# A change to a kernel

A Trainium2 kernel in Tile. Each change is traced through the code before it is run; then its result is given, and at the end why.

## The inputs

From the reference program:

~~~python
D_MODEL = 1024
BATCH = 1
SEQ = 1024
DEPTH = 2
CTX_LEN = 256
GRID_W = 64
Q_BLOCK = 128
ROPE_THETA = 10000.0
NORM_EPS = 1e-6
N_MIXERS = 2
GQA_HEADS = 16
GQA_KV_HEADS = 4
GQA_GROUP = GQA_HEADS // GQA_KV_HEADS
GQA_HEAD_DIM = 64
GQA_WIDTH = GQA_HEADS * GQA_HEAD_DIM
GQA_KV_WIDTH = GQA_KV_HEADS * GQA_HEAD_DIM
GQA_IN_COLS = 2 * GQA_KV_WIDTH + 2 * GQA_WIDTH
GQA_CTX_COLS = 2 * GQA_KV_WIDTH
MLA_HEADS = 16
MLA_NOPE = 64
MLA_ROPE = 32
MLA_V = 64
MLA_Q_LORA = 384
MLA_KV_LORA = 256
MLA_WIDTH = MLA_HEADS * MLA_V
MLA_CTX_COLS = MLA_KV_LORA + MLA_ROPE
MLA_IN_COLS = MLA_CTX_COLS + MLA_Q_LORA + MLA_WIDTH
kernel_name = "hybrid_gqa_mla_diffusion_block"
_drawn_inputs = setup_inputs
def setup_inputs(seed: int = 0) -> dict:
    key = jax.random.key(seed)
    ks = jax.random.split(key, 24)
    D = D_MODEL
    return {
        "x": _normal(ks[0], (BATCH, SEQ, D), 1.0),
        "c": _normal(ks[1], (BATCH, D), 1.0),
        "ctx": _normal(ks[2], (BATCH, CTX_LEN, D), 1.0),
        "c_ctx": _normal(ks[3], (D,), 1.0),
        "l0_w_mod": _normal(ks[4], (D, 3 * D), 0.5 * D ** -0.5),
        "l0_b_mod": _normal(ks[5], (3 * D,), 0.01),
        "l0_norm": _gain(ks[6], D),
        "l0_w_in": _normal(ks[7], (D, GQA_IN_COLS), D ** -0.5),
        "l0_q_norm": _gain(ks[8], GQA_HEAD_DIM),
        "l0_k_norm": _gain(ks[9], GQA_HEAD_DIM),
        "l0_w_out": _normal(ks[10], (GQA_WIDTH, D), GQA_WIDTH ** -0.5),
        "l1_w_mod": _normal(ks[11], (D, 3 * D), 0.5 * D ** -0.5),
        "l1_b_mod": _normal(ks[12], (3 * D,), 0.01),
        "l1_norm": _gain(ks[13], D),
        "l1_w_in": _normal(ks[14], (D, MLA_IN_COLS), D ** -0.5),
        "l1_kv_a_norm": _gain(ks[15], MLA_KV_LORA),
        "l1_w_kv_b": _normal(ks[16], (MLA_KV_LORA, MLA_HEADS * (MLA_NOPE + MLA_V)), MLA_KV_LORA ** -0.5),
        "l1_q_a_norm": _gain(ks[17], MLA_Q_LORA),
        "l1_w_q_b": _normal(ks[18], (MLA_Q_LORA, MLA_HEADS * (MLA_NOPE + MLA_ROPE)), MLA_Q_LORA ** -0.5),
        "l1_q_norm": _gain(ks[19], MLA_NOPE + MLA_ROPE),
        "l1_k_nope_norm": _gain(ks[20], MLA_NOPE),
        "l1_k_rope_norm": _gain(ks[21], MLA_ROPE),
        "l1_w_out": _normal(ks[22], (MLA_WIDTH, D), MLA_WIDTH ** -0.5),
    }
def setup_inputs(seed=0):
    import zlib
    import numpy as np
    out = dict(_drawn_inputs(seed))
    spreads = {}
    factors = {'ctx': 8.0,
     'c_ctx': 3.369,
     'l0_b_mod': 8.0,
     'l0_norm': 8.0,
     'l0_q_norm': 8.0,
     'l0_k_norm': 8.0,
     'l1_b_mod': 8.0,
     'l1_norm': 8.0,
     'l1_kv_a_norm': 8.0,
     'l1_q_a_norm': 8.0,
     'l1_w_q_b': 4.025,
     'l1_q_norm': 8.0,
     'l1_k_nope_norm': 8.0,
     'l1_k_rope_norm': 21.726}
    for name, (base, spread) in spreads.items():
        noise = np.random.default_rng([zlib.crc32(name.encode()), seed]).standard_normal(out[name].shape)
        drawn = base * np.exp(spread * noise) if base else spread * noise
        out[name] = __import__('jax').numpy.asarray(drawn.astype(out[name].dtype))
    for name, factor in factors.items():
        out[name] = (out[name] * factor).astype(out[name].dtype)
    return out
~~~

## The kernel

This version passes the check below. Parts that the changes do not touch are left out, as marked.

~~~python
from contextlib import ExitStack
import numpy as np
import concourse.bass as bass
import concourse.tile as tile
from concourse import mybir
from concourse.masks import make_identity
from concourse._compat import with_exitstack
F32 = mybir.dt.float32
F32R = mybir.dt.float32r
BF16 = mybir.dt.bfloat16
AF = mybir.ActivationFunctionType
ALU = mybir.AluOpType
AX = mybir.AxisListType
PSUM = bass.MemoryType.PSUM
DRAM = bass.MemoryType.DRAM
P = 128
D = 1024
KT = D // P
NL = 1024
NC = 256
NT = NL + NC
TL = NL // P
TT = NT // P
EPS = 1e-6
def raw(ap):
    return ap.bitcast(F32)
@with_exitstack
def hybrid_kernel(ctx: ExitStack, tc: tile.TileContext, ins: dict, out: bass.AP):
# ... lines 29 to 32 left out
    const = ctx.enter_context(tc.tile_pool(name="const", bufs=1))
    dram = ctx.enter_context(tc.tile_pool(name="dram", bufs=1, space=DRAM))
    ring = ctx.enter_context(tc.tile_pool(name="ring", bufs=2))
    rawp = ctx.enter_context(tc.tile_pool(name="raw", bufs=3))
    sm_pool = ctx.enter_context(tc.tile_pool(name="sm", bufs=3))
    ident = const.tile([P, P], F32, name="ident")
    make_identity(nc, ident)
    mhalf = const.tile([P, 8], F32, name="mhalf")
    pool.memset(mhalf, -0.5)
    twos = const.tile([P, 32], F32, name="twos")
    pool.memset(twos, 2.0)
    x1d = dram.tile([NT, D], F32, name="x1d")
    gated = [dram.tile([2, D], F32, name=f"gated{i}") for i in range(2)]
    q0h = dram.tile([8, P, NT], F32, name="q0h")
    q0l = dram.tile([8, P, NT], F32, name="q0l")
    k0h = dram.tile([2, P, NT], F32, name="k0h")
    k0l = dram.tile([2, P, NT], F32, name="k0l")
    q1h = dram.tile([16, 96, NL], F32, name="q1h")
    q1l = dram.tile([16, 96, NL], F32, name="q1l")
    k1h = dram.tile([8, P, NT], F32, name="k1h")
    k1l = dram.tile([8, P, NT], F32, name="k1l")
    qad = dram.tile([2, 3, P, NL], F32, name="qad")
    kr1h = dram.tile([32, NT], F32, name="kr1h")
    kr1l = dram.tile([32, NT], F32, name="kr1l")
    vd = [dram.tile([n, TT, P, 256], F32, name=f"vd{n}") for n in (1, 4)]
    sgd = [dram.tile([8, P, NT], F32, name="sgd0"), dram.tile([8, P, NL], F32, name="sgd1")]
    od = [dram.tile([8, P, NT], F32, name="od0"), dram.tile([8, P, NL], F32, name="od1")]
    def in_order(engine):
        return tc.manual_schedule(engines={engine})
    def split(hi, lo, src):
        act.copy(hi, src)
        dve.tensor_sub(lo, src, raw(hi))
    def mm3(ps, lh, ll, rh, rl, ks, first=True, last=True, between=None):
        ks = list(ks)
        for i, k in enumerate(ks):
            pe.matmul(ps, lhsT=lh(k), rhs=rh(k), start=first and i == 0, stop=False)
            pe.matmul(ps, lhsT=lh(k), rhs=rl(k), start=False, stop=False)
            pe.matmul(ps, lhsT=ll(k), rhs=rh(k), start=False, stop=last and i == len(ks) - 1)
            if between is not None:
                between(i)
    def staged(items, *stages):
        items = list(items)
        held = {}
        for t in range(len(items) + len(stages) - 1):
            for j, stage in enumerate(stages):
                i = t - j
                if 0 <= i < len(items):
                    held[i] = stage(items[i], held.get(i))
    def later(item, held):
        return held
    def rstd_of(small, ss, n, tag):
        w = ss.shape[-1]
        ms = small.tile([P, w], F32, name=tag + "_ms", tag=tag + "_ms")
        dve.tensor_scalar(ms, ss, 1.0 / n, EPS, op0=ALU.mult, op1=ALU.add)
        rs = small.tile([P, w], F32, name=tag + "_rs", tag=tag + "_rs")
        pool.tensor_tensor(rs, ms, mhalf[:, :w], op=ALU.pow)
        return rs
    def ring_pair(dtype=F32R):
        a = ring.tile([P, 4096], dtype, name="wa", tag="wa")
        b = ring.tile([P, 4096], dtype, name="wb", tag="wb")
        return a, b
    lo_turn = [0]
    def sub_any(lo, a, b, share):
        lo_turn[0] += 1
        eng = dve if share and lo_turn[0] % share == 0 else pool
        eng.tensor_sub(lo, a, b)
    def load_weight(w, kt, c0, cols, share=2, slot=None, todo=None):
# ... lines 100 to 105 left out
        for k in range(0, kt, step):
            for c in range(0, cols, wid):
                n = min(step, kt - k)
                def piece(k=k, n=n, c=c):
                    r = rawp.tile([P, 1024], F32, name="wraw", tag="wraw")
                    rv = r[:, : n * wid].rearrange("p (k n) -> p k n", n=wid)
                    ks, cs = slice(k, k + n), slice(c, c + wid)
                    sp.dma_start(rv, src[:, ks, cs])
                    for j in range(n):
                        act.copy(wh[:, k + j, cs], rv[:, j, :])
                        sub_any(wl[:, k + j, cs], rv[:, j, :], raw(wh[:, k + j, cs]), share)
# ... lines 117 to 121 left out
    fold = const.tile([P, 2], F32, name="fold")
    colsT = const.tile([P, 2, 32], F32, name="colsT")
    A = [const.tile([P, KT, 2], F32, name=f"A{i}") for i in range(2)]
    Bv = [const.tile([P, KT, 2], F32, name=f"B{i}") for i in range(2)]
    def cond_setup(sb, ps):
        rows = sb.tile([P, 1024], F32, name="condrows", tag="xt")[:16, :P]
        sp.dma_start(rows[0:8, :], ins["c"][0].rearrange("(a p) -> a p", p=P))
        sp.dma_start(rows[8:16, :], ins["c_ctx"].rearrange("(a p) -> a p", p=P))
        dve.reduce_sum(fold, ident.rearrange("p (j i) -> p i j", j=4)[:, 0:2, :], axis=AX.X)
        t = ps.tile([P, 512], F32, name="tp", tag="tp")[:, :16]
        pe.transpose(t, rows, ident[:16, :16])
        th = const.tile([P, 16], F32, name="condth")
        act.activation(th, t, AF.Tanh, scale=0.5)
        u = const.tile([P, 16], F32, name="condu")
        dve.scalar_tensor_tensor(u, th, 1.0, t, op0=ALU.add, op1=ALU.mult)
        dve.tensor_scalar(s32[:, :, 0:2], u.rearrange("p (j k) -> p k j", k=KT), 0.5, None, op0=ALU.mult)
    def cols_setup(sb, ps):
        rows = sb.tile([P, 1024], F32, name="colrows", tag="xt")[:64, :P]
        for l in range(2):
            sp.dma_start(rows[32 * l:32 * l + 24, :], ins[f"l{l}_b_mod"].rearrange("(a p) -> a p", p=P))
            sp.dma_start(rows[32 * l + 24:32 * l + 32, :], ins[f"l{l}_norm"].rearrange("(a p) -> a p", p=P))
        t = ps.tile([P, 512], F32, name="tp", tag="tp")[:, :64]
        pe.transpose(t, rows, ident[:64, :64])
        dve.tensor_copy(colsT, t.rearrange("p (l j) -> p l j", l=2))
    def mod_sections(which, pool_of, bufs, rowp, ps_mod, ps_tp, lag):
        plan = {}
        at_step = 0
        for l, sec, half in which:
# ... lines 150 to 152 left out
            for k in range(KT):
                def load(k=k, st=st, w=w, c0=sec * D + half * 512):
                    st[k] = pool_of.tile([P, 512], F32, name="mraw", tag="mraw", bufs=bufs)
                    sp.dma_start(st[k], w[k * P:(k + 1) * P, c0:c0 + 512])
                plan.setdefault(at_step, []).append(load)
                at_step += 1
                if k % 4 == 3:
                    def mult(ks=range(k - 3, k + 1), st=st):
                        if ks[0] == 0:
                            st["pm"] = ps_mod.tile([P, 512], F32, name="pm", tag="pm")
                        for q in ks:
                            c = 32 * (q % 4)
                            pe.matmul(st["pm"][c:c + 32, :], lhsT=s32[:, q, :], rhs=st.pop(q), start=q < 4, stop=q >= 4)
                    plan.setdefault(at_step - 1 + lag, []).append(mult)
            def rows(st=st, half=half):
                st["row"] = rowp.tile([P, 512], F32, name="modrow", tag="w512")
                (act.copy if half else dve.tensor_copy)(st["row"], st["pm"])
            def end(st=st, l=l, sec=sec, half=half, cs=cs):
                if sec == 2:
                    brow = rowp.tile([P, 512], F32, name="modbrow", tag="w512")[:2, :]
# ... lines 173 to 175 left out
                    pg = ps_tp.tile([P, 512], F32, name="tp", tag="tp")[:2, :]
# ... lines 177 to 180 left out
                t = ps_tp.tile([P, 512], F32, name="tp", tag="tp")
                for k in range(KT // 2):
                    pe.matmul(t[:, 2 * k:2 * k + 2], lhsT=st["row"][:, k * P:(k + 1) * P], rhs=fold, start=True, stop=True)
                tv = t[:, :KT].rearrange("p (k j) -> p k j", j=2)
                k0 = 4 * half
                ks = slice(k0, k0 + 4)
                bias = colsT[:, l, 8 * sec + k0:8 * sec + k0 + 4].unsqueeze(2).broadcast_to([P, 4, 2])
                if sec == 0:
                    dve.tensor_tensor(Bv[l][:, ks, :], tv, bias, op=ALU.add)
                else:
                    nw = colsT[:, l, 24 + k0:24 + k0 + 4].unsqueeze(2).broadcast_to([P, 4, 2])
                    s1 = const.tile([P, 4, 2], F32, name="mods1", tag="mods1")
                    dve.tensor_tensor(s1, tv, bias, op=ALU.add)
                    dve.scalar_tensor_tensor(A[l][:, ks, :], s1, 1.0, nw, op0=ALU.add, op1=ALU.mult)
            last = at_step - 1 + lag
            plan.setdefault(last, []).append(rows)
            plan.setdefault(last + min(lag, 2), []).append(end)
        for t in range(max(plan) + 1):
            for fn in plan.get(t, ()):
                fn()
            yield
    def drain(gen):
        for _ in gen:
            pass
    def norm_rows(xt, small):
        junk = small.tile([P, D], BF16, name="junk", tag="junk", bufs=1)
        ss = small.tile([P, 1], F32, name="xss", tag="xss")
        act.activation(junk, xt, AF.Square, accum_out=ss)
        rs = rstd_of(small, ss, D, "x")
        dve.tensor_scalar(xt, xt, rs, None, op0=ALU.mult)
    def modulate(l, pair, xs, hT, ps_tp, tmpp, share=2, k2s=range(KT // 2)):
        cond = 1 if pair == 4 else 0
        hh, hl = hT[cond]
        cs = slice(0, 256) if cond else slice(pair * 256, pair * 256 + 256)
        for k2 in k2s:
            t = ps_tp.tile([P, 512], F32, name="tp", tag="tp")
            for kk in range(2):
                for j in range(2):
                    k = 2 * k2 + kk
                    pe.transpose(t[:, kk * 256 + j * P: kk * 256 + (j + 1) * P], xs[j][:, k * P:(k + 1) * P], ident)
            h = tmpp.tile([P, 512], F32, name="hmod", tag="w512")
            for kk in range(2):
                k = 2 * k2 + kk
                dve.tensor_scalar(h[:, kk * 256:(kk + 1) * 256], t[:, kk * 256:(kk + 1) * 256],
                                  A[l][:, k, cond:cond + 1], Bv[l][:, k, cond:cond + 1], op0=ALU.mult, op1=ALU.add)
            hv = h.rearrange("p (k n) -> p k n", k=2)
            hi = hh[:, 2 * k2:2 * k2 + 2, cs]
            act.copy(hi, hv)
            sub_any(hl[:, 2 * k2:2 * k2 + 2, cs], hv, raw(hi), share)
    def h_cols(hT, tt):
        hh, hl = hT[0 if tt < TL else 1]
        cs = slice((tt % TL) * P, (tt % TL + 1) * P)
        return (lambda k: hh[:, k, cs]), (lambda k: hl[:, k, cs])
    def alloc_hT(st, name, n):
        tiles = st.enter_context(tc.tile_pool(name=name, bufs=1, reuse_waits="tile"))
        return tiles.tile([P, KT, n], F32R, name="hh"), tiles.tile([P, KT, n], F32R, name="hl")
    def gate_slice(l, c, m, s0, n, w, hT, ps_mm, wk):
        hh, hl = hT[0 if s0 < NL else 1]
        hs = slice(s0 % NL, s0 % NL + n)
        ms = slice(m * P, (m + 1) * P)
        ps = ps_mm.tile([P, 512], F32, name="mm", tag="mm")
        mm3(ps[:, :n], lambda k: w[0][:, k, ms], lambda k: w[1][:, k, ms],
            lambda k: hh[:, k, hs], lambda k: hl[:, k, hs], range(KT))
        th = wk.tile([P, 512], F32, name="gth", tag="w512")
        act.activation(th[:, :n], ps[:, :n], AF.Tanh, scale=0.5)
        dve.scalar_tensor_tensor(th[:, :n], th[:, :n], 1.0, ps[:, :n], op0=ALU.add, op1=ALU.mult)
        sp.dma_start(sgd[l][4 * c + m, :, s0:s0 + n], th[:, :n])
    class Attention:
        def __init__(self, l, units, ops):
            self.l, self.units, self.ops = l, units, ops
            self.state = {}
            self.vcache = {}
            self.kcache = {}
            self.sm = sm_pool
            self.step = 0
            self.deferred = []
            self.started = 0
            self.done = 0
            self.todo = []
            self.spare = None
            self.chunks = []
            self.last_lat = [u for u in units if u["kind"] == "lat"][-1]
        def open_early(self, st):
            l = self.l
            self.kp = st.enter_context(tc.tile_pool(name=f"kp{l}", bufs=self.ops["kbufs"], side="right", reuse_waits="tile"))
            self.qp = st.enter_context(tc.tile_pool(name=f"qp{l}", bufs=self.ops["qbufs"], side="right", reuse_waits="tile"))
            self.ps_m = st.enter_context(tc.tile_pool(name=f"psm{l}", bufs=1, space=PSUM, side="right", reuse_waits="tile"))
        def open_late(self, st, stp):
            l = self.l
            self.op = st.enter_context(tc.tile_pool(name=f"op{l}", bufs=3 - l, reuse_waits="tile"))
            if not l:
                self.qp2 = stp.enter_context(tc.tile_pool(name="qp0b", bufs=1, reuse_waits="tile"))
            self.vp = stp.enter_context(tc.tile_pool(name=f"vp{l}", bufs=1 + l, reuse_waits="tile"))
            self.pp = stp.enter_context(tc.tile_pool(name=f"pp{l}", bufs=4, reuse_waits="tile"))
            self.ap = stp.enter_context(tc.tile_pool(name=f"ap{l}", bufs=2, reuse_waits="tile"))
            self.rd = st.enter_context(tc.tile_pool(name=f"rd{l}", bufs=4, space=DRAM))
            self.ps_s = stp.enter_context(tc.tile_pool(name=f"pss{l}", bufs=2, space=PSUM, reuse_waits="tile"))
            self.ps_o = stp.enter_context(tc.tile_pool(name=f"pso{l}", bufs=2, space=PSUM, reuse_waits="tile"))
        def load_v(self, u):
            key, w = u["vg"], self.ops["vw"]
            if key not in self.vcache:
                v = self.vp.tile([P, TT, w], F32, name="v", tag="v")
                c0 = key[1]
                sp.dma_start(v, vd[self.l][key[0]].rearrange("t p n -> p t n")[:, :, c0:c0 + w])
                self.vcache[key] = v
            return self.vcache[key]
        def do_max(self, u, step):
            s = self.state[id(u)]
            kind, i = step
            m = self.ps_m.tile([P, 1024], F32, name="mx", tag="mx")
            if kind == "lat":
                for n in range(2):
                    pe.matmul(m[:, n * 512:(n + 1) * 512], lhsT=s["mq"][:, i * P:(i + 1) * P],
                              rhs=s["mk"][:, n * 512:(n + 1) * 512], start=True, stop=True)
                dve.reduce_max(s["mA"][:, i:i + 1], m, axis=AX.X)
            else:
                for n in range(4):
                    q = 4 * i + n
                    pe.matmul(m[:, n * 256:(n + 1) * 256], lhsT=s["mq"][:, q * P:(q + 1) * P],
                              rhs=s["mk"][:, NL:NT], start=True, stop=True)
                dve.reduce_max(s["mB"][:, 4 * i:4 * i + 4], m.rearrange("p (a b) -> p a b", a=4), axis=AX.X)
        def do_shift(self, u):
            s = self.state[id(u)]
            parts = [s[m] for m in ("mA", "mB") if m in s]
            def turn():
                t = self.spare
                if t is None:
                    t = self.ps_m.tile([P, 1024], F32, name="mx", tag="mx")
                t = t[:8, 256:512]
                for i, m in enumerate(parts):
                    pe.transpose(t[:, i * P:(i + 1) * P], m, ident)
                r = self.sm.tile([8, P], F32R, name="crow", tag="crow")
                if len(parts) == 2:
                    dve.reduce_max(r, t.rearrange("p (a b) -> p b a", a=2), axis=AX.X)
                else:
                    dve.tensor_copy(r, t[:, :P])
                sp.dma_start(raw(s["crow"]), raw(r))
            self.later((2, turn))
        def start_unit(self):
            u = self.units[self.started]
            s = self.ops["load"](u, self)
            if u["kind"] == "lat":
                s["mA"] = self.sm.tile([P, 8], F32, name="mA", tag="mA")
            s["mB"] = self.sm.tile([P, 8], F32, name="mB", tag="mB")
            self.state[id(u)] = s
            if u["kind"] == "lat":
                self.todo += [(u, ("lat", i)) for i in range(8)]
            self.todo += [(u, ("ctx", 0)), (u, ("ctx", 1))]
            self.started += 1
        def maxima(self, upto, limit):
            while self.done < upto:
                if not self.todo and self.started < min(limit, len(self.units)):
                    self.start_unit()
                if not self.todo:
                    break
                u, m = self.todo.pop(0)
                self.done += 1
                self.do_max(u, m)
                if m == ("ctx", 1):
                    self.do_shift(u)
        def do_scores(self, u, kts):
            s = self.state[id(u)]
            p2 = self.pp.tile([P, 2, 1024], F32, name="p", tag="p")
            for a, kt in enumerate(kts):
                ps = self.ps_s.tile([P, 1024], F32, name="st", tag="st")
                prods = self.ops["scores"](s, kt)
                for j, (lh, rf) in enumerate(prods):
                    for n in range(2):
                        pe.matmul(ps[:, n * 512:(n + 1) * 512], lhsT=lh, rhs=rf(n),
                                  start=(j == 0), stop=(j == len(prods) - 1))
                act.activation(p2[:, a, :], ps, AF.Exp, scale=self.ops["scale"])
            self.add_up(u, kts, p2)
            return p2
        def add_up(self, u, kts, p2):
            s = self.state[id(u)]
            i = u["kts"].index(kts[0]) // 2
            end = len(u["kts"]) // 2 - 1
            both = [p2[:, a, :] for a in range(2)]
            parts = s.setdefault("parts", [])
            def add(b):
                a = s.get("sum")
                t = self.ap.tile([P, 1024], F32, name="acp", tag="acp") if len(parts) == 2 else a
                pool.tensor_add(t, a, b)
                s["sum"] = t
            def more(b):
                if not parts:
                    s["sum"] = b
                parts.append(b)
                if len(parts) > 1:
                    add(b)
            if i == end and u is self.last_lat and self.l:
                s["total"] = [s["sum"]] + both
                return
            if i in (7,):
                t = self.ap.tile([P, 1024], F32, name="acd", tag="acd")
                def chunk(n):
                    ns = slice(n * 512, n * 512 + 512)
                    dve.reduce_sum(t[:, ns], p2.rearrange("p a n -> p n a")[:, ns, :], axis=AX.X)
                self.chunks += [lambda: chunk(0), lambda: chunk(1)]
                s["acd"] = t
                return
            for b in both:
                more(b)
            if "acd" in s:
                more(s.pop("acd"))
            if i == end:
                s["total"] = [s["sum"]]
        def chunk(self):
            if self.chunks:
                self.chunks.pop(0)()
        def do_av(self, u, group, p2):
            s = self.state[id(u)]
            kts = u["kts"]
            if group[0] == kts[0]:
                s["av"] = self.ps_o.tile([P, 512], F32, name="av", tag="av")
                s["v"] = self.load_v(u)
            for a, kt in enumerate(group):
                for n in range(2):
                    pe.matmul(s["av"][64 * n:64 * n + 64, :], lhsT=s["v"][:, kt, u["vc"]:u["vc"] + 64],
                              rhs=p2[:, a, n * 512:(n + 1) * 512], start=kt == kts[0], stop=kt == kts[-1])
            if group[-1] == kts[-1]:
                self.finish(u)
                self.spare = s["av"]
        def later(self, *stages):
            for gap, fn in stages:
                self.deferred.append((self.step + gap, fn))
        def run_deferred(self, upto):
            due = sorted((d for d in self.deferred if d[0] <= upto), key=lambda d: d[0])
            self.deferred = [d for d in self.deferred if d[0] > upto]
            for d in due:
                d[1]()
        def finish(self, u):
            l, op, sm = self.l, self.op, self.sm
            s = self.state.pop(id(u))
            lat = u["kind"] == "lat"
            o = op.tile([P, 512], F32, name="os", tag="os")
            act.copy(o, s["av"])
            rb = op.tile([P, 512], F32, name="rb", tag="rb")
            sg = op.tile([P, 512], F32, name="sg", tag="sg")
            def parts(dst):
                if lat:
                    r = slice(64 * u["par"], 64 * u["par"] + 64)
                    return [(slice(64 * n, 64 * n + 64), dst[u["pair"], r, 512 * n:512 * n + 512], lambda t: t)
                            for n in range(2)]
                g = u["g"]
                return [(slice(0, P), dst[2 * g:2 * g + 2, :, NL:].rearrange("a p n -> p a n"),
                         lambda t: t.rearrange("p (a n) -> p a n", a=2))]
            for rows, src, view in parts(sgd[l]):
                sp.dma_start(view(sg[rows, :]), src)
            rrow = self.rd.tile([2, 512], F32, name="rrow", tag="rrow")
            cs = sm.tile([P, 8], F32, name="cs", tag="cs")
            def total_up():
                t = s["av"]
                for i, part in enumerate(s["total"]):
                    for q in range(4):
                        pe.matmul(t[32 * q:32 * q + 32, :256], lhsT=twos, rhs=part[:, q * 256:q * 256 + 256],
                                  start=i == 0, stop=i == len(s["total"]) - 1)
                act.copy(rb[:, :256], t[:, :256])
                for q in range(4):
                    sp.dma_start(cs[32 * q:32 * q + 32, :], rb[32 * q:32 * q + 1, :256])
            def invert():
                cr = sm.tile([P, 8], F32, name="cr", tag="cr")
                dve.reciprocal(cr, cs)
                sp.dma_start(rrow.rearrange("o (a b) -> (o a) b", b=8), cr)
            def spread():
                for n in range(2):
                    sp.dma_start(rb[64 * n:64 * n + 64, :], rrow[n:n + 1, :].broadcast_to([64, 512]))
            def scale():
                pool.tensor_mul(rb, rb, sg)
                pool.tensor_mul(o, o, rb)
            def store():
                for rows, dst, view in parts(od[l]):
                    sp.dma_start(dst, view(o[rows, :]))
            self.later((2, total_up), (4, invert), (6, spread), (8, scale), (10, store))
        def run(self, lead, ahead, extra, tail):
            held = []
            base = self.step
            pairs = [(t, u, u["kts"][i:i + 2]) for t, u in enumerate(self.units) for i in range(0, len(u["kts"]), 2)]
            with tc.manual_schedule(engines={mybir.EngineType.PE, mybir.EngineType.DVE}):
                for t, u, kts in pairs:
                    if kts[0] == u["kts"][0]:
                        for v in self.units[t:t + 2]:
                            self.load_v(v)
                        while self.started < min(t + 1 + ahead, len(self.units)):
                            self.start_unit()
                    self.maxima(self.step - base + 1 + lead, t + 1 + ahead)
                    self.chunk()
                    self.run_deferred(self.step)
                    if len(held) == 2:
                        self.do_av(*held.pop(0))
                    self.maxima(self.step - base + 2 + lead, t + 1 + ahead)
                    self.chunk()
                    held.append((u, kts, self.do_scores(u, kts)))
                    if extra and (self.step - base) % 4 == 2:
                        extra.pop(0)()
                    self.step += 2
                while self.chunks:
                    self.chunk()
                tail()
                for h in held:
                    self.do_av(*h)
                    self.run_deferred(self.step)
                    self.step += 2
            self.run_deferred(self.step)
        def flush(self):
            self.run_deferred(1 << 30)
    def fetch_o(l, tt, r, ks):
        cs = slice(tt * P, (tt + 1) * P)
        sp.dma_start(r.rearrange("p (k n) -> p k n", n=P)[:, ks, :], od[l][ks, :, cs].rearrange("k p n -> p k n"))
    def fetch_first(l, n):
        rs = [rawp.tile([P, D], F32, name="oraw", tag="wraw") for _ in range(n)]
        for tt, r in enumerate(rs):
            fetch_o(l, tt, r, slice(0, KT - 1))
        return rs
    def out_proj(l, ws, resid, sink, nt, op, xp, gp, ps_y, first, started, by_half):
        gb = {}
        together = len(first)
        def load(tt):
            oh = op.tile([P, KT, P], F32R, name="oh", tag="oh")
            ol = op.tile([P, KT, P], F32R, name="ol", tag="ol")
            xt = xp.tile([P, D], F32, name="xt", tag="xt")
            ys = [ps_y.tile([P, 512], F32, name="y", tag="mm") for _ in range(2)]
            return oh, ol, xt, ys
        def load_x(tt, t):
            cond = 0 if tt < TL else 1
            if cond not in gb:
                gb[cond] = gp.tile([P, D], F32, name="gb", tag="gb")
                sp.dma_start(gb[cond], gated[l][cond:cond + 1, :].broadcast_to([P, D]))
            sp.dma_start(t[2], resid(tt))
        def split_o(t, r, ks):
            oh, ol = t[:2]
            rv = r.rearrange("p (k n) -> p k n", n=P)[:, ks, :]
            act.copy(oh[:, ks, :], rv)
            dve.tensor_sub(ol[:, ks, :], rv, raw(oh[:, ks, :]))
        def mult(t, ks, first, last):
            oh, ol, xt, ys = t
            for n in range(2):
                wh, wl = ws[n]
                mm3(ys[n], lambda k: oh[:, k, :], lambda k: ol[:, k, :],
                    lambda k: wh[:, k, :], lambda k: wl[:, k, :], ks, first, last)
        def add(tt, t):
            oh, ol, xt, ys = t
            cond = 0 if tt < TL else 1
            for n in range(2):
                ns = slice(n * 512, (n + 1) * 512)
                yt = op.tile([P, 512], F32, name="yt", tag="yt")
                dve.tensor_mul(yt, ys[n], gb[cond][:, ns])
                (dve if n else pool).tensor_add(xt[:, ns], xt[:, ns], yt)
                if tt == nt - 1 and by_half:
                    sink(tt, xt, ns)
            if not (tt == nt - 1 and by_half):
                sink(tt, xt)
        ready = [load(tt) for tt in range(together)]
        for tt, t in enumerate(ready):
            split_o(t, first[tt], slice(0, KT - 1))
        started()
        for tt, t in enumerate(ready):
            fetch_o(l, tt, first[tt], slice(KT - 1, KT))
            split_o(t, first[tt], slice(KT - 1, KT))
        for tt, t in enumerate(ready):
            load_x(tt, t)
        for t in ready:
            mult(t, range(KT - 1), True, False)
        for tt in range(together):
            mult(ready[tt], range(KT - 1, KT), False, True)
            add(tt, ready[tt])
        for tt in range(together, nt):
            t = load(tt)
            r = rawp.tile([P, D], F32, name="oraw", tag="wraw")
            fetch_o(l, tt, r, slice(0, KT))
            split_o(t, r, slice(0, KT))
            load_x(tt, t)
            mult(t, range(KT), True, True)
            add(tt, t)
    w_in0 = ins["l0_w_in"]
    st0 = ExitStack()
    stP = ExitStack()
    ps_mm = stP.enter_context(tc.tile_pool(name="psmm0", bufs=3, space=PSUM, reuse_waits="tile"))
    stT = ExitStack()
    ps_tp = stT.enter_context(tc.tile_pool(name="pstp0", bufs=3, space=PSUM, reuse_waits="tile"))
    ps_mod = stT.enter_context(tc.tile_pool(name="psmod0", bufs=2, space=PSUM, reuse_waits="tile"))
    right = dict(side="right", reuse_waits="tile")
    s32 = stT.enter_context(tc.tile_pool(name="conds", bufs=1, **right)).tile([P, KT, 32], F32, name="s32")
    pool.memset(s32, 0.0)
    stR = ExitStack()
    xp = stR.enter_context(tc.tile_pool(name="xp0", bufs=4, **right))
    wk = stR.enter_context(tc.tile_pool(name="wk0", bufs=5, **right))
    small = stR.enter_context(tc.tile_pool(name="sml0", bufs=3, **right))
    xs_all = {}
    def load_pair(pair):
        xs_all[pair] = []
        for j in range(2):
            tt = 2 * pair + j
            xt = xp.tile([P, D], F32, name="xt", tag="xt")
            src = x_in[tt * P:(tt + 1) * P, :] if tt < TL else ctx_in[(tt - TL) * P:(tt - TL + 1) * P, :]
            sp.dma_start(xt, src)
            norm_rows(xt, small)
            xs_all[pair].append(xt)
    def proj_part(ps, tt, w, cols, ks, first, last, between=None):
        lh, ll = h_cols(hT, tt)
        mm3(ps[:, :cols], lh, ll, lambda k: w[0][:, k, :], lambda k: w[1][:, k, :], ks, first, last, between)
    lat = st0.enter_context(tc.tile_pool(name="hlat0", bufs=1, reuse_waits="tile"))
    hT = [(lat.tile([P, KT, NL], F32R, name="hh"), lat.tile([P, KT, NL], F32R, name="hl")), None]
    begun = {}
    with tc.tile_pool(name="modw", bufs=1, reuse_waits="tile") as mp:
# ... lines 586 to 600 left out
        for tt in range(2):
            begun[tt] = ps_mm.tile([P, 512], F32, name="mm", tag="mm")
# ... lines 603 to 605 left out
        begun[2] = ps_mm.tile([P, 512], F32, name="mm", tag="mm")
        proj_part(begun[2], 2, wkv, 512, range(4), True, False)
        drain(gen)
    cxt = st0.enter_context(tc.tile_pool(name="hctx0", bufs=1, reuse_waits="tile"))
    hT[1] = (cxt.tile([P, KT, NC], F32R, name="hhc"), cxt.tile([P, KT, NC], F32R, name="hlc"))
    for pair in range(2):
        modulate(0, pair, xs_all[pair], hT, ps_tp, wk, 1, range(2, 4))
    tab = stR.enter_context(tc.tile_pool(name="tab0", bufs=1, **right))
    sg2 = stR.enter_context(tc.tile_pool(name="stg0", bufs=2, **right))
    def rope_gain(nm, tp_):
        cw = tp_.tile([P, TL, 64], F32, name=f"cw_{nm}")
        sw = tp_.tile([P, TL, 64], F32, name=f"sw_{nm}")
        w = tp_.tile([P, 64], F32, name=f"w_{nm}")
# ... lines 619 to 630 left out
    def head_norm(ps, nh, tt, tabset):
        cw, sw, w = tabset
        n = nh * 64
        sq = wk.tile([P, 512], F32, name="sq", tag="w512")
        act.activation(sq[:, :n], ps, AF.Square)
        ss = small.tile([P, 8], F32, name="hss", tag="hss")
        dve.reduce_sum(ss[:, :nh], sq[:, :n].rearrange("p (h d) -> p h d", d=64), axis=AX.X)
        rs = rstd_of(small, ss[:, :nh], 64, f"h{nh}")
        pv = ps.rearrange("p (h d) -> p h d", d=64)
        t1 = wk.tile([P, 512], F32, name="t1", tag="w512")
        t1v = t1[:, :n].rearrange("p (h d) -> p h d", d=64)
        if tt < TL:
            dve.tensor_tensor(t1v, pv, cw[:, tt, :].unsqueeze(1).broadcast_to([P, nh, 64]), op=ALU.mult)
            t2 = wk.tile([P, 512], F32, name="t2", tag="w512")
# ... lines 645 to 655 left out
    def head_store(qn, nh, tt, dst_h, dst_l, pair0):
        tp = ps_tp.tile([P, 512], F32, name="tp", tag="tp")
        npair = nh // 2
        for j in range(npair):
            pe.transpose(tp[:, j * P:(j + 1) * P], qn[:, j * P:(j + 1) * P], ident)
        th = sg2.tile([P, 4, P], F32R, name="th", tag="th")
        tl = sg2.tile([P, 4, P], F32R, name="tl", tag="tl")
        split(th[:, :npair, :], tl[:, :npair, :], tp[:, :npair * P].rearrange("p (a n) -> p a n", n=P))
        cs = slice(tt * P, (tt + 1) * P)
        sp.dma_start(dst_h[pair0:pair0 + npair, :, cs].rearrange("a p n -> p a n"), raw(th[:, :npair, :]))
        sp.dma_start(dst_l[pair0:pair0 + npair, :, cs].rearrange("a p n -> p a n"), raw(tl[:, :npair, :]))
    def proj_tile(tt, w, cols, between=None):
        part = begun.pop(tt, None)
        ps = ps_mm.tile([P, 512], F32, name="mm", tag="mm") if part is None else part
        proj_part(ps, tt, w, cols, range(KT) if part is None else range(4, KT), part is None, True, between)
        return ps
    def kv_stage(tt, _):
        if tt % 2 == 0 and 2 <= tt and tt + 2 < TT:
            load_pair(tt // 2 + 1)
        ps = proj_tile(tt, wkv, 512)
        kn = head_norm(ps[:, :256], 4, tt, tabs["k"])
        v = wk.tile([P, 512], F32, name="v0", tag="w512")
        act.copy(v[:, :256], ps[:, 256:512])
        sp.dma_start(vd[0][0, tt], v[:, :256])
        if tt % 2 == 0 and 2 <= tt and tt + 2 < TT:
            modulate(0, tt // 2 + 1, xs_all[tt // 2 + 1], hT, ps_tp, wk)
        return kn
# ... lines 683 to 686 left out
    tabs["q"] = rope_gain("q", stR.enter_context(tc.tile_pool(name="tabq0", bufs=1, **right)))
    wk = stR.enter_context(tc.tile_pool(name="wk0q", bufs=6, **right))
    sg2 = stR.enter_context(tc.tile_pool(name="stg0q", bufs=2, **right))
    small = stR.enter_context(tc.tile_pool(name="sml0q", bufs=3, **right))
    mp = stR.enter_context(tc.tile_pool(name="modw2", bufs=1, **right))
    mods = mod_sections([(l, sec, n) for l, sec in ((0, 2), (1, 0), (1, 1), (1, 2)) for n in range(2)], mp, 8, wk,
                        ps_mod, ps_tp, 2)
    def q_chunk(c, w):
        def first(tt, _):
            ps = proj_tile(tt, w, 512, lambda k: k % 2 and (c or tt >= 3) and next(mods, None))
            return head_norm(ps, 8, tt, tabs["q"])
        staged(range(TT), first, lambda tt, qn: head_store(qn, 8, tt, q0h, q0l, 4 * c))
# ... lines 699 to 706 left out
    def l0_load(u, at):
# ... lines 708 to 711 left out
        if g not in at.kcache:
            KA = kp.tile([P, NT], F32R, name="KA", tag="KA")
            KB = kp.tile([65, NT], F32R, name="KB", tag="KB")
# ... lines 715 to 719 left out
        KA, KB = at.kcache[g]["KA"], at.kcache[g]["KB"]
        qp = at.qp if at.started % 4 < 3 else at.qp2
        QA = qp.tile([P, NL], F32R, name="QA", tag="QA")
        QB = qp.tile([65, NL], F32R, name="QB", tag="QB")
# ... lines 724 to 739 left out
    def l0_scores(s, kt):
        ks = slice(kt * P, (kt + 1) * P)
        return [(s["KA"][:, ks], lambda n: s["QA"][:, n * 512:(n + 1) * 512]),
                (s["KB"][:, ks], lambda n: s["QB"][:, n * 512:(n + 1) * 512])]
# ... lines 744 to 754 left out
    def gate_path(l, c, w, hT, nt, ps_mm, wk):
        for m in range(4):
            for s0 in range(0, nt, 512):
                gate_slice(l, c, m, s0, min(512, nt - s0), w, hT, ps_mm, wk)
    at = Attention(0, units, dict(scale=0.125, load=l0_load, scores=l0_scores, kbufs=2, qbufs=3, vw=256))
    stE = ExitStack()
    with tc.tile_pool(name="wkg0a", bufs=4, **right) as wkg:
# ... lines 762 to 764 left out
    with tc.tile_pool(name="wkg0b", bufs=2, **right) as wkg:
# ... lines 766 to 786 left out
    ps_mm = stP.enter_context(tc.tile_pool(name="psmm1", bufs=4, **rpsum))
    ps_tp = stT.enter_context(tc.tile_pool(name="pstp1", bufs=4, **rpsum))
    with ExitStack() as st:
        xp = st.enter_context(tc.tile_pool(name="xpp0", bufs=4, **right))
        gp = st.enter_context(tc.tile_pool(name="gp0", bufs=1, **right))
        wk = st.enter_context(tc.tile_pool(name="wk1a", bufs=3, **right))
        small = st.enter_context(tc.tile_pool(name="sml1a", bufs=3, **right))
        stO = ExitStack()
        op = stO.enter_context(tc.tile_pool(name="opp0", bufs=3, **right))
        hold = []
        hT1 = []
        def flush(upto):
            while len(hold) >= upto and hold:
                pair, xs = hold.pop(0)
                modulate(1, pair, xs, hT1, ps_tp, wk)
        xs_of = {}
        def sink0(tt, xt):
            if tt < TL:
                sp.dma_start(x1d[tt * P:(tt + 1) * P, :], xt)
            norm_rows(xt, small)
            xs_of.setdefault(tt // 2, []).append(xt)
            if tt % 2 == 0:
                flush(1)
            else:
                hold.append((tt // 2, xs_of[tt // 2]))
        def started0():
            at.flush()
            stL.close()
            hT1.append(alloc_hT(stl, "hlat1", NL))
        def resid0(tt):
            return x_in[tt * P:(tt + 1) * P, :] if tt < TL else ctx_in[(tt - TL) * P:(tt - TL + 1) * P, :]
# ... lines 818 to 822 left out
    def proj1(tt, w, cols):
        ps = ps_mm.tile([P, 512], F32, name="mm", tag="mm")
        lh, ll = h_cols(hT, tt)
        mm3(ps[:, :cols], lh, ll, lambda k: w[0][:, k, :], lambda k: w[1][:, k, :], range(KT))
        return ps
    def bcast(tab, name, n):
        t = tab.tile([P, n], F32, name="bc_" + name)
        sp.dma_start(t, ins[name].rearrange("(o d) -> o d", o=1).broadcast_to([P, n]))
        return t
    def rope_tables(tab):
        cosB = tab.tile([P, TL, 32], F32, name="cosB")
        sinB = tab.tile([P, TL, 32], F32, name="sinB")
        sp.dma_start(cosB, ins["rope_cos1"].rearrange("(t p) d -> p t d", p=P))
        sp.dma_start(sinB, ins["rope_sin1"].rearrange("(t p) d -> p t d", p=P))
        return cosB, sinB
    stQ = ExitStack()
    qtab = stQ.enter_context(tc.tile_pool(name="tab1b", bufs=1, **right))
# ... lines 840 to 842 left out
    with ExitStack() as st:
        tab = st.enter_context(tc.tile_pool(name="tab1a", bufs=1, **right))
        wk = st.enter_context(tc.tile_pool(name="wk1b", bufs=6, **right))
        sg2 = st.enter_context(tc.tile_pool(name="stg1a", bufs=2, **right))
        latp = st.enter_context(tc.tile_pool(name="latp1a", bufs=4, **right))
        small = st.enter_context(tc.tile_pool(name="sml1b", bufs=3, **right))
        w_kva = bcast(tab, "l1_kv_a_norm", 256)
        w_kr = bcast(tab, "l1_k_rope_norm", 32)
        w_kn = tab.tile([P, 1], F32, name="w_kn")
# ... lines 852 to 856 left out
        def kv_compress(tt, _):
            ps = proj1(tt, wkvr, 288)
            ss = small.tile([P, 2], F32, name="kvss", tag="kvss")
            sq = wk.tile([P, 512], F32, name="sq", tag="w512")
            act.activation(sq[:, :256], ps[:, :256], AF.Square, accum_out=ss[:, 0:1])
            act.activation(sq[:, 256:288], ps[:, 256:288], AF.Square, accum_out=ss[:, 1:2])
            ms = small.tile([P, 2], F32, name="kvms", tag="kvms")
            dve.tensor_scalar(ms[:, 0:1], ss[:, 0:1], 1.0 / 256, EPS, op0=ALU.mult, op1=ALU.add)
            dve.tensor_scalar(ms[:, 1:2], ss[:, 1:2], 1.0 / 32, EPS, op0=ALU.mult, op1=ALU.add)
            rs = small.tile([P, 2], F32, name="kvrs", tag="kvrs")
            pool.tensor_tensor(rs, ms, mhalf[:, :2], op=ALU.pow)
            kn = wk.tile([P, 512], F32, name="kvn", tag="w512")
            dve.scalar_tensor_tensor(kn[:, :256], ps[:, :256], rs[:, 0:1], w_kva, op0=ALU.mult, op1=ALU.mult)
            dve.scalar_tensor_tensor(kn[:, 256:288], ps[:, 256:288], rs[:, 1:2], w_kr, op0=ALU.mult, op1=ALU.mult)
            if tt < TL:
                r_ = kn[:, 256:288]
                t2 = small.tile([P, 2, 2, 8], F32, name="krt2", tag="krt2")
# ... lines 874 to 877 left out
                t3 = small.tile([P, 32], F32, name="krt3", tag="krt3")
# ... lines 879 to 881 left out
        def kv_latent(tt, kn):
            cs = slice(tt * P, (tt + 1) * P)
            tp = ps_tp.tile([P, 512], F32, name="tp", tag="tp")
# ... lines 885 to 887 left out
            kvh = latp.tile([P, 2, P], F32R, name="kvh", tag="lat_h")
            kvl = latp.tile([P, 2, P], F32R, name="kvl", tag="lat_l")
            split(kvh, kvl, tp[:, :256].rearrange("p (a n) -> p a n", a=2))
            a = small.tile([32, P], F32R, name="krh", tag="krh", bufs=2)
            b = small.tile([32, P], F32R, name="krl", tag="krl", bufs=2)
# ... lines 893 to 896 left out
        def scale_k(kn, psk, rs):
            dve.tensor_tensor(kn.rearrange("p (h d) -> p h d", d=64), psk.rearrange("p (h d) -> p h d", d=64),
                              rs.unsqueeze(2).broadcast_to([P, 8, 64]), op=ALU.mult)
        def kv_expand(tt, kv):
            kvh, kvl = kv
            held, todo = [], []
            for g2 in range(2):
                hs = slice(8 * g2, 8 * g2 + 8)
                psk = ps_mm.tile([P, 512], F32, name="mmk", tag="mm")
                mm3(psk, lambda k: kvh[:, k, :], lambda k: kvl[:, k, :],
                    lambda k: wkv_v[0][:, k, hs, 0, :], lambda k: wkv_v[1][:, k, hs, 0, :], range(2))
                psv = ps_mm.tile([P, 512], F32, name="mmv", tag="mm")
                mm3(psv, lambda k: kvh[:, k, :], lambda k: kvl[:, k, :],
                    lambda k: wkv_v[0][:, k, hs, 1, :], lambda k: wkv_v[1][:, k, hs, 1, :], range(2))
                sq = wk.tile([P, 512], F32, name="sq", tag="w512")
                act.activation(sq, psk, AF.Square)
                ss = small.tile([P, 8], F32, name="kss", tag="kss")
                dve.reduce_sum(ss, sq.rearrange("p (h d) -> p h d", d=64), axis=AX.X)
                rs = rstd_of(small, ss, 64, "kn")
                if g2:
                    scale_k(*todo[0])
                v = sg2.tile([P, 512], F32, name="v1", tag="v1")
                act.copy(v, psv)
                sp.dma_start(vd[1][2 * g2:2 * g2 + 2, tt].rearrange("g p n -> p g n"), v.rearrange("p (g n) -> p g n", g=2))
                kn = wk.tile([P, 512], F32, name="kn", tag="w512")
# ... lines 922 to 925 left out
        def kv_store(tt, held):
            cs = slice(tt * P, (tt + 1) * P)
            for g2 in range(2):
                kn = held[g2]
                tp = ps_tp.tile([P, 512], F32, name="tp", tag="tp")
                for j in range(4):
                    pe.transpose(tp[:, j * P:(j + 1) * P], kn[:, j * P:(j + 1) * P], ident)
                th = sg2.tile([P, 4, P], F32R, name="th", tag="th")
                tl = sg2.tile([P, 4, P], F32R, name="tl", tag="tl")
# ... lines 935 to 942 left out
    def l1_load(u, at):
# ... lines 944 to 946 left out
        KH = kp.tile([97, NT], F32R, name="KH", tag="KH")
        KL = kp.tile([96, NT], F32R, name="KL", tag="KL")
        QH = qp.tile([97, NL], F32R, name="QH", tag="QH")
        QL = qp.tile([96, NL], F32R, name="QL", tag="QL")
# ... lines 951 to 958 left out
    def l1_scores(s, kt):
        ks = slice(kt * P, (kt + 1) * P)
        return [(s["KH"][0:96, ks], lambda n: s["QL"][:, n * 512:(n + 1) * 512]),
                (s["KL"][:, ks], lambda n: s["QH"][0:96, n * 512:(n + 1) * 512]),
                (s["KH"][:, ks], lambda n: s["QH"][:, n * 512:(n + 1) * 512])]
# ... lines 964 to 972 left out
    with ExitStack() as st:
        wk = st.enter_context(tc.tile_pool(name="wk1c", bufs=8, **right))
        sg2 = st.enter_context(tc.tile_pool(name="stg1b", bufs=2, **right))
        latp = st.enter_context(tc.tile_pool(name="latp1b", bufs=3, **right))
        wqp = st.enter_context(tc.tile_pool(name="wqp", bufs=1, **right))
        small = st.enter_context(tc.tile_pool(name="sml1c", bufs=3, **right))
        tab = st.enter_context(tc.tile_pool(name="tab1c", bufs=1, **right))
        cwq = tab.tile([P, TL, 96], F32, name="cwq")
        swq = tab.tile([P, TL, 32], F32, name="swq")
# ... lines 982 to 990 left out
        def q_compress(tt, _):
            ps = proj1(tt, wqa, 384)
            ss = small.tile([P, 1], F32, name="qass", tag="qass")
            sq = wk.tile([P, 512], F32, name="sq", tag="w512")
            act.activation(sq[:, :384], ps[:, :384], AF.Square, accum_out=ss)
            rs = rstd_of(small, ss, 384, "qa")
            qn = wk.tile([P, 512], F32, name="qan", tag="w512")
            dve.scalar_tensor_tensor(qn[:, :384], ps[:, :384], rs, w_qa, op0=ALU.mult, op1=ALU.mult)
            return qn
        def q_latent(tt, qn):
            cs = slice(tt * P, (tt + 1) * P)
            tp = ps_tp.tile([P, 512], F32, name="tp", tag="tp")
            for j in range(3):
                pe.transpose(tp[:, j * P:(j + 1) * P], qn[:, j * P:(j + 1) * P], ident)
            qah = latp.tile([P, 3, P], F32R, name="qah", tag="qah")
            qal = latp.tile([P, 3, P], F32R, name="qal", tag="qal")
            split(qah, qal, tp[:, :384].rearrange("p (a n) -> p a n", n=P))
            sp.dma_start(qad[0, :, :, cs].rearrange("a p n -> p a n"), raw(qah))
            sp.dma_start(qad[1, :, :, cs].rearrange("a p n -> p a n"), raw(qal))
            return qah, qal
        def q_fetch(tt, _):
            cs = slice(tt * P, (tt + 1) * P)
            qah = latp.tile([P, 3, P], F32R, name="qah", tag="qah")
            qal = latp.tile([P, 3, P], F32R, name="qal", tag="qal")
            sp.dma_start(raw(qah), qad[0, :, :, cs].rearrange("a p n -> p a n"))
            sp.dma_start(raw(qal), qad[1, :, :, cs].rearrange("a p n -> p a n"))
            return qah, qal
        def q_expand(tt, c, w, lat):
            qah, qal = lat
            held = []
            for q4 in range(2):
                ns = slice(384 * q4, 384 * q4 + 384)
                ps = ps_mm.tile([P, 512], F32, name="mm", tag="mm")
                mm3(ps[:, :384], lambda k: qah[:, k, :], lambda k: qal[:, k, :],
                    lambda k: w[0][:, k, ns], lambda k: w[1][:, k, ns], range(3))
                sq = wk.tile([P, 512], F32, name="sq", tag="w512")
                act.activation(sq[:, :384], ps[:, :384], AF.Square)
                ss = small.tile([P, 4], F32, name="qss", tag="qss")
                dve.reduce_sum(ss, sq[:, :384].rearrange("p (h d) -> p h d", d=96), axis=AX.X)
                rs = rstd_of(small, ss, 96, "q")
                pv = ps[:, :384].rearrange("p (h d) -> p h d", d=96)
                t1 = wk.tile([P, 512], F32, name="t1", tag="w512")
                t1v = t1[:, :384].rearrange("p (h d) -> p h d", d=96)
                dve.tensor_tensor(t1v, pv, cwq[:, tt, :].unsqueeze(1).broadcast_to([P, 4, 96]), op=ALU.mult)
                t2 = small.tile([P, 4, 2, 2, 8], F32, name="qt2", tag="qt2")
# ... lines 1036 to 1044 left out
        def q_store(tt, c, held):
            cs = slice(tt * P, (tt + 1) * P)
            for q4 in range(2):
                h0 = 8 * c + 4 * q4
                tp = ps_tp.tile([P, 512], F32, name="tp", tag="tp")
                for j in range(4):
                    pe.transpose(tp[:96, j * P:(j + 1) * P], held[q4][:, j * 96:(j + 1) * 96], ident)
                th = sg2.tile([P, 4, P], F32R, name="th", tag="th")
                tl = sg2.tile([P, 4, P], F32R, name="tl", tag="tl")
                split(th[:96], tl[:96], tp[:96, :].rearrange("p (a n) -> p a n", n=P))
                sp.dma_start(q1h[h0:h0 + 4, :, cs].rearrange("a p n -> p a n"), raw(th[:96]))
                sp.dma_start(q1l[h0:h0 + 4, :, cs].rearrange("a p n -> p a n"), raw(tl[:96]))
        wqb = [load_weight(ins["l1_w_q_b"], 3, 0, 768,
                           slot=[wqp.tile([P, 2304], F32R, name=n) for n in ("wqa1", "wqb1")])]
        wg = load_weight(w_in1, KT, 672, 512)
        slices = [(m, s0) for m in range(4) for s0 in (0, 512)]
        def expand(c):
            return lambda tt, lat: q_expand(tt, c, wqb[c], lat)
        def store(c):
            return lambda tt, held: q_store(tt, c, held)
        def gate(plan):
            def fn(tt, held):
                for _ in range(plan[tt]):
                    gate_slice(1, 0, *todo_g.pop(0), 512, wg, hT, ps_mm, wk)
                return held
            return fn
# ... lines 1071 to 1078 left out
    with tc.tile_pool(name="wkg1", bufs=4, **right) as wkg:
# ... lines 1080 to 1096 left out
    with ExitStack() as st:
        op = st.enter_context(tc.tile_pool(name="opp1", bufs=4, **right))
        xp = st.enter_context(tc.tile_pool(name="xpp1", bufs=3, **right))
        gp = st.enter_context(tc.tile_pool(name="gp1", bufs=1, **right))
        ps_y = st.enter_context(tc.tile_pool(name="psy1", bufs=6, **rpsum))
        def sink1(tt, xt, ns=slice(0, D)):
            sp.dma_start(out[0, tt * P:(tt + 1) * P, ns], xt[:, ns])
        def started1():
            at.flush()
            stL.close()
        out_proj(1, wo, lambda tt: x1d[tt * P:(tt + 1) * P, :], sink1, TL, op, xp, gp, ps_y, first, started1, True)
_INS = ["x", "c", "ctx", "c_ctx", "l0_w_mod", "l0_b_mod", "l0_norm", "l0_w_in", "l0_q_norm", "l0_k_norm", "l0_w_out",
        "l1_w_mod", "l1_b_mod", "l1_norm", "l1_w_in", "l1_kv_a_norm", "l1_w_kv_b", "l1_q_a_norm", "l1_w_q_b",
        "l1_q_norm", "l1_k_nope_norm", "l1_k_rope_norm", "l1_w_out"]
def _rope(rot_dim):
    f = np.float32
    row = np.repeat(np.arange(NL // 64, dtype=f), 64)
    col = np.tile(np.arange(64, dtype=f), NL // 64)
    axis = rot_dim // 2
    inv = np.power(f(10000.0), -np.arange(0, axis, 2, dtype=f) / f(axis)).astype(f)
    ar, ac = row[:, None] * inv[None, :], col[:, None] * inv[None, :]
    ang = np.concatenate([ar, ar, ac, ac], axis=-1).astype(f)
    sign = np.repeat(np.array([-1, 1, -1, 1], dtype=f), rot_dim // 4)
    return np.cos(ang).astype(f), (np.sin(ang) * sign).astype(f)
def kernel(**inputs):
# ... lines 1122 to 1128 left out
    for name, a in feed.items():
        arrays[f"in_{name}"] = a
        aps[name] = nc.dram_tensor(f"in_{name}", a.shape, mybir.dt.from_np(a.dtype), kind="ExternalInput").ap()
    out = nc.dram_tensor("out_0", (1, NL, D), F32, kind="ExternalOutput").ap()
# ... lines 1133 to 1137 left out
~~~

## The check

Each version is built for the chip and then run in the instruction-level simulator with its race detector on. The run must end, and the outputs must be finite and agree with the reference within bounds. A version can fail by a data race, a semaphore race, a deadlock, NaN or inf, wrong values, a read of memory that it has not written, or a refusal by the build. The simulator fills memory that was never written with NaN and refuses most reads of bytes that still belong to an earlier tile. Tile gives a tile its slot at its first write; tiles of one tag take their slots in the order in which the code first writes them, while other ready work may be reordered; a deadlock over slots is found when the kernel is built. The race detector takes semaphore waits and drains, with what follows from them, as order. Queue order serves between TensorE's matmuls and transposes, except in the row-tile case below; on another engine it does not order a compute instruction's write after an earlier compute instruction's read, whatever the distance. It also counts as data races, when nothing orders them, two engines on one PSUM bank and 32-partition quadrant, reads included; two matmuls from different row tiles of one tiling mode into one bank and quadrant; and two Pool instructions in which different Q7 cores both read or both write the same 16 partitions, the cores being counted from each operand's start partition. A wait on an engine's compute instruction covers its earlier compute instructions. Most reads of SBUF or PSUM bytes last written under another tensor's name are refused, padding included.

## Change 1, to the kernel above

~~~diff
--- before.py
+++ after.py
@@ -371,11 +371,11 @@
             if i == end and u is self.last_lat and self.l:
                 s["total"] = [s["sum"]] + both
                 return
-            if i in (7,):
+            if i in (1, 3):
                 t = self.ap.tile([P, 1024], F32, name="acd", tag="acd")
                 def chunk(n):
                     ns = slice(n * 512, n * 512 + 512)
-                    dve.reduce_sum(t[:, ns], p2.rearrange("p a n -> p n a")[:, ns, :], axis=AX.X)
+                    dve.reduce_sum(t[:, ns], p2[:, :, ns].rearrange("p a n -> p n a"), axis=AX.X)
                 self.chunks += [lambda: chunk(0), lambda: chunk(1)]
                 s["acd"] = t
                 return
~~~

### Trace

1. The diff, in order.
   - `if i in (7,):` becomes `if i in (1, 3):`. This touches which key-tile pairs go through tag `acd` of pool `ap{l}` (`[P,1024]` F32), `self.chunks` and `s["acd"]`.
   - The operand of `dve.reduce_sum` changes from `p2.rearrange(...)[:, ns, :]` to `p2[:, :, ns].rearrange("p a n -> p n a")`.

2. Trip counts. `v` holds TT = 10 key tiles. A lat unit covers latent and context keys, since `mA` and `mB` are both taken. Its tile list sits in left-out lines, but ten keys tiles give five pairs, i = 0..4, with `end` = 4. A ctx unit uses keys NL:NT, tiles 8 and 9, so i = 0 only. The value 7 was therefore never met, and the `acd` path was dead code. It now becomes live.

3. The reduce operand. p2 is `[P,2,1024]`. For n=1, `p2[:, :, 512:1024]` viewed as p n a is `[P,512,2]` with steps 1 and 1024. The old slice selects the same elements. The output `t[:, 512:1024]` is `[P,512]` F32, reduced over a, the free axis X. It is legal on VectorE in SBUF and equals the old view.

4. Does new tag `acd` fit? It adds 2 × 4096 = 8192 bytes. Layer 0 attention from printed pools: ring 65536, raw 12288, kp 20480, qp 24576, qp2 8192, op 18432, vp 10240, pp 32768, ap 8192 + 8192. That is 208896. Constants are about 1376 and sm about 1920, giving 212192. The Trainium skill gives 224 − 16 = 208 KiB usable, 212992. About 800 bytes remain. Tiles in left-out lines and layer 1's `kbufs` and `vw` are unseen, so no refusal is shown.

5. Are the chunks emitted before the read of `acd`? At i=1, `do_scores` appends two chunks. The next trip calls `self.chunk()` twice before its own `do_scores`, so both halves of t are written. Then i=2 runs `more(b)` twice and `more(s.pop("acd"))`, where Pool adds t. Writes precede the read and Tile supplies the semaphores. The same holds from i=3 to i=4 for an ordinary unit.

6. Sum for an ordinary lat unit. At i=0, `parts` reaches 2, so `acp` is allocated as b0+b1. i=2 adds two parts in place, then the acd of i=1. i=4 adds two parts, then the acd of i=3, and `s["total"] = [s["sum"]]`. All ten tiles count. Reallocation of `acp` needs `len(parts) == 2`, met once.

7. Slots. Each unit takes two `acd` tiles from two slots; each is released after a Pool add one pair later. p2 has four slots and is read by chunks one pair later and by `do_av` two pairs later. No slot wait of `acd` or p2 points back at a later instruction, so no cycle appears through them.

8. What does the last lat unit of layer 1 do? Ahead of everything stands `if i == end and u is self.last_lat and self.l: s["total"] = [s["sum"]] + both; return`. At i=3 `s["acd"]` was set to the sum of tiles 6 and 7 and the function returned. At i=4 the early return comes before `if "acd" in s`. Thus `total` holds tiles 0–5 (i=0,1,2) plus tiles 8 and 9. Tiles 6 and 7 are missing from the denominator, while `do_av` still includes them in the numerator. With 7 in the tuple nothing was ever pending there.

9. Size of the error. `do_shift` takes each query's maximum over all keys, so exp is about 1 at the best key. Layer 1 gains are scaled by 8 (q), 8 (k nope) and 21.726 (k rope). If base gains are near 1, |q| ≈ 8√96 ≈ 78 and |k| ≈ √(64·64 + 472·32) ≈ 139. With scale about 1/√96 the scores spread by about 78·139/96 ≈ 113. The gap between best and next key is then tens, typically 113/3.2 ≈ 35. Some 205 of 1024 queries have their best key in tiles 6–7. A gap above 88–103, where fp32 exp reaches zero, occurs in roughly 5–8 % of those, around ten queries.

10. Consequence. For such a query `total` is 0, `dve.reciprocal(cr, cs)` gives inf, `rb*sg` and `o*rb` give inf or NaN, and `split_o` computes inf − inf, a NaN that spreads through the projection row. Where the gap is smaller, values are finite but grossly too large.

11. Weighing. The missing term is certain in layer 1's last unit; order, operand legality and slots close. Space is tight but not shown to fail. The scaled gains favour zero denominators, so non-finite values are forecast, with finite wrong values as second choice if the base gains are much smaller.

Verdict before the run: it produces NaN or inf (chance of passing: 3 in 100).

### Result

The version produced NaN or inf.

~~~text
NonfiniteError: cr_14589 has 10 nonfinite elements, 0.9765625%
~~~

## Trying a fix

Step 8 found this fault. `cr_14589` is the `[P, 8]` reciprocal tile of `invert`; 10 of its 1024 elements, the printed 0.9765625%, are nonfinite, matching step 10's zero denominators. The early return must hand the pending `acd` to `s["total"]`.

~~~diff
--- before.py
+++ after.py
@@ -370,5 +370,5 @@
                     add(b)
             if i == end and u is self.last_lat and self.l:
-                s["total"] = [s["sum"]] + both
+                s["total"] = [s[m] for m in ("sum", "acd") if m in s] + both
                 return
             if i in (1, 3):
~~~

The last unit's `total` becomes `sum` with tiles 0 to 5, `acd` with 6 and 7, and the halves for 8 and 9, so all ten are counted. `total_up` sets start and stop from the list's length, so four parts work. Both chunks of `acd` are issued before the last pair's scores. The tile lives until `total_up` in the same pool as `sum`, adding no slot. A fault after the first nonfinite value, such as a later race, may still be hidden. Chance of passing: 90 in 100.

The patched version passed the check.

The run confirms that the fourth pair's sum now reaches `s["total"]` and that no further fault stops the check; the patched version was not run on a chip. The patch cures the fault and gives up no part of the change.

## Why change 1 failed

The rule comes from the code: numerator and denominator must cover the same keys, and here `do_av` counts a pair that the early return leaves out of `s["total"]`. Before the change `(7,)` never matched with five pairs, so nothing was pending at that return. The message names no unit, but the patch changes the total of the last layer 1 lat unit alone, and with it the check passes, so the reported `cr` is that unit's. A chip would compute the same short sum, so it is harmed too (not run).

The trace in hindsight. Step 8 decided it, and steps 9 and 10 carried it to the non-finite reciprocal. Step 7 is false in two places. "Each unit takes two `acd` tiles" does not hold for a ctx unit, which by step 2 has only i = 0 and takes none. "each is released after a Pool add one pair later" fails for the second `acd` of the last layer 1 lat unit: no Pool add reads it in the failing version, and in the patched version `total_up`'s matmuls do.

Step 2 and the tile numbers in step 8 rest on the unprinted `kts` lists. Step 9 rests on an unprinted layer 1 scale and assumed base gains; its estimate was of the right size. The result settles step 4's space doubt: the kernel was built. The patched version keeps the rewritten `reduce_sum` operand and passes, which agrees with step 3.

To carry over. When a change makes a dormant branch live that parks a partial result for a later trip, check every early return on the later trips, including the special case of the last unit, for a path that skips the pickup.
